# A change to a kernel

A Trainium2 kernel in Tile for eight cores. Each change is traced through the code before it is run; then its result is given, and at the end why.

## The inputs

From the reference program:

~~~python
D_MODEL = 1024
BATCH = 1
SEQ = 256
DEPTH = 2
CHUNK = 64
N_META = 16
SSM_WIDTH = D_MODEL // 2
SSM_GROUP = 16
N_SSM_GROUPS = SSM_WIDTH // SSM_GROUP
SSM_STATE = 64
HEAD_DIM = 64
ATTN_HEADS = (D_MODEL // 2) // HEAD_DIM
ATTN_WIDTH = ATTN_HEADS * HEAD_DIM
Q_BLOCK = 128
D_FF = 2816
N_BRANCH = 2
RMS_EPS = 1e-6
DT_MIN, DT_MAX = 1e-3, 1e-1
IN_WIDTH = SSM_WIDTH + 3 * ATTN_WIDTH + ATTN_HEADS + N_BRANCH * D_MODEL
kernel_name = "hybrid_s5_fox_macaron_meta"
~~~

The reference program's inputs, by name, type and shape, before any split over the cores:

~~~text
x: bfloat16 [1, 256, 1024]
meta: bfloat16 [16, 1024]
g_ffn1: bfloat16 [2, 1024]
w1_gate: bfloat16 [2, 1024, 2816]
w1_up: bfloat16 [2, 1024, 2816]
w1_down: bfloat16 [2, 2816, 1024]
g_mix: bfloat16 [2, 1024]
w_in: bfloat16 [2, 1024, 4104]
b_gate: bfloat16 [2, 2048]
b_f: bfloat16 [2, 8]
ssm_a_re: bfloat16 [2, 32, 64]
ssm_a_im: bfloat16 [2, 32, 64]
ssm_log_dt: bfloat16 [2, 32]
ssm_b_re: bfloat16 [2, 32, 64, 16]
ssm_b_im: bfloat16 [2, 32, 64, 16]
ssm_c_re: bfloat16 [2, 32, 16, 64]
ssm_c_im: bfloat16 [2, 32, 16, 64]
ssm_d: bfloat16 [2, 512]
w_glu: bfloat16 [2, 512, 1024]
w_br_a: bfloat16 [2, 512, 1024]
w_br_b: bfloat16 [2, 512, 1024]
w_o: bfloat16 [2, 1024, 1024]
g_ffn2: bfloat16 [2, 1024]
w2_gate: bfloat16 [2, 1024, 2816]
w2_up: bfloat16 [2, 1024, 2816]
w2_down: bfloat16 [2, 2816, 1024]
g_final: bfloat16 [1024]
~~~

## The kernel

This version passes the check below. Parts that the changes do not touch are left out, as marked.

~~~python
import math
import ml_dtypes
import numpy as np
import concourse.bass as bass
from concourse import mybir
S8 = ("core_a", "core_b", "hbm")
BF = mybir.dt.bfloat16
F32 = mybir.dt.float32
H = mybir.dt.float16
I32 = mybir.dt.int32
AF = mybir.ActivationFunctionType
ALU = mybir.AluOpType
AX = mybir.AxisListType
L = 272
NM = 16
EPS = 1e-6
NEG = -1e30
PRE = 1.0 / 32
def input_shard_spec():
    return {
        "w1_gate": (None, None, S8), "w1_up": (None, None, S8), "w1_down": (None, None, S8),
        "w2_gate": (None, None, S8), "w2_up": (None, None, S8), "w2_down": (None, None, S8),
        "b_f": (None, S8),
        "ssm_a_re": (None, S8, None), "ssm_a_im": (None, S8, None), "ssm_log_dt": (None, S8),
        "ssm_b_re": (None, S8, None, None), "ssm_b_im": (None, S8, None, None),
        "ssm_c_re": (None, S8, None, None), "ssm_c_im": (None, S8, None, None),
        "ssm_d": (None, S8),
        "w_br_a": (None, None, S8), "w_br_b": (None, None, S8), "w_o": (None, None, S8),
    }
class Chunk:
    def __init__(self, name, start, meta):
        self.name = name
        self.start = start
        self.meta = meta
    @property
    def T(self):
        return 128 + self.meta
    def drop_meta(self):
        return Chunk(self.name, self.start + self.meta, 0)
    @property
    def sl(self):
        return slice(self.start, self.start + self.T)
def kernel(tc, ins, outs):
    nc = tc.nc
    from contextlib import ExitStack
    with ExitStack() as es:
        _body(tc, nc, ins, outs, es)
def _body(tc, nc, ins, outs, es):
    per = es.enter_context(tc.sbuf_pool(name="per", bufs=1))
    wk = es.enter_context(tc.sbuf_pool(name="wk", bufs=2))
    psg = es.enter_context(tc.psum_pool(name="psg", bufs=3))
    psd = es.enter_context(tc.psum_pool(name="psd", bufs=2))
    pss = es.enter_context(tc.psum_pool(name="pss", bufs=3))
    V, A, G, PE, SP = nc.vector, nc.scalar, nc.gpsimd, nc.tensor, nc.sync
    cnt = [0]
    def P(shape, dt, name):
        return per.tile(shape, dt, name=name)
    def W(shape, dt, tag, bufs=None):
        cnt[0] += 1
        kw = {} if bufs is None else {"bufs": bufs}
        return wk.tile(shape, dt, name=f"{tag}_{cnt[0]}", tag=tag, **kw)
    def PS(pool, shape, dt, tag):
        cnt[0] += 1
        return pool.tile(shape, dt, name=f"{tag}_{cnt[0]}", tag=tag)
    pid = SP.partition_id()
    SYNC = mybir.DependencyInfo(mybir.DependencyClass.Sync, mybir.DependencyReason.DATA)
    NOSYNC = mybir.DependencyInfo(mybir.DependencyClass.NoSync, mybir.DependencyReason.DATA)
    bulk = []
    depth = [8]
    def load(out, in_):
        d = SP.dma_start(out=out, in_=in_)
        if len(bulk) >= depth[0]:
            tc.add_manual_dep(d.ins, bulk[-depth[0]].name, SYNC, reason="bounded weight prefetch")
        bulk.append(d.ins)
        return d
    cn = np.zeros((128, 566), np.float32)
    ii = np.arange(128)[:, None]
# ... lines 78 to 82 left out
            cn[:, 528 + j * 4 + g] = ((ii[:, 0] // 64) + 2 * j == g)
    for g in range(4):
        cn[:, 536 + g] = (ii[:, 0] // 16 == g)
    cn[:, 540:550] = 16 * np.arange(10)
    cn[:, 550:566] = np.arange(16)
    cdram = nc.inline_tensor(cn.astype(ml_dtypes.bfloat16), name="constblock")
    xt = P([128, 2, 1024], BF, "xt")
    xm = P([16, 1024], BF, "xm")
    xo = P([128, 2, 128], BF, "xo")
    xmo = P([16, 128], BF, "xmo")
    cb = P([128, 566], BF, "cb")
    gst = P([8, 128], BF, "gst")
    A.dma_start(out=cb[:], in_=cdram[:, :])
    SP.dma_start(out=xt[:, 0, :], in_=ins["x"][0, 0:128, :])
    A.dma_start(out=xm[:], in_=ins["meta"][:, :])
    SP.dma_start(out=gst[:], in_=ins["g_ffn1"][0].rearrange("(k p) -> k p", p=128))
    SP.dma_start(out=xt[:, 1, :], in_=ins["x"][0, 128:256, :])
    prm = P([128, 3, 4], BF, "prm")
    bst = P([128, 2, 4, 16], BF, "bst")
    cstt = P([64, 2, 2, 64], BF, "cstt")
    dst = P([64, 2], BF, "dst")
    bfb = P([128, 2], BF, "bfb")
    bg = P([128, 2, 2], BF, "bg")
    gown = P([128, 7], BF, "gown")
    wts = {}
    def own(n):
        return bass.ds(pid * n, n)
    with nc.allow_non_contiguous_dma(reason="small parameter columns"):
        for i, n in enumerate(("ssm_a_re", "ssm_a_im")):
            SP.dma_start(out=prm[:, i, :].rearrange("q (l j) -> q l j", l=2),
                         in_=ins[n].rearrange("l (j g) p -> (g p) l j", g=2))
        for g in range(2):
            SP.dma_start(out=prm[64 * g:64 * g + 64, 2, :].rearrange("q (l j) -> q l j", l=2),
                         in_=ins["ssm_log_dt"].rearrange("l (j g) -> g l j", g=2)[g:g + 1].to_broadcast([64, 2, 2]))
    def load_ffn(l, w):
        kw = {"tag": f"ffw{l}{w}"[:3] + ("X" if (l, w) in ((0, 1), (1, 2)) else f"{l}{w}")}
        g = per.tile([128, 8, 352], BF, name=f"wg{l}{w}", tag="g" + kw["tag"])
        u = per.tile([128, 8, 352], BF, name=f"wu{l}{w}", tag="u" + kw["tag"])
        d = per.tile([118, 8, 3, 128], BF, name=f"wd{l}{w}", tag="d" + kw["tag"])
        gs = ins[f"w{w}_gate"][l].rearrange("(k p) f -> p k f", p=128)
        us = ins[f"w{w}_up"][l].rearrange("(k p) f -> p k f", p=128)
        for k in (0, 4):
            load(g[:, k:k + 4, :], gs[:, k:k + 4, :])
        for k in (0, 4):
            load(u[:, k:k + 4, :], us[:, k:k + 4, :])
        if (l, w) == (0, 1):
            mix_params()
        ds = ins[f"w{w}_down"][l].rearrange("(r q) f -> r q f", r=8)
        for r in (0, 4):
            load(d[0:117, r:r + 4, :, :].rearrange("m r j f -> m r (j f)"),
                 ds[r:r + 4, 0:351, :].rearrange("r (m j) f -> m r (j f)", j=3))
        load(d[117:118, :, 0, :], ds[:, 351:352, :].rearrange("r m f -> m r f"))
        if (l, w) == (0, 1):
            own_params()
        wts[l, w] = (g, u, d)
    def load_mix(l):
        wi = P([128, 8, 513], BF, f"wi{l}")
        src = ins["w_in"][l].rearrange("(k p) f -> p k f", p=128)
        for (o, base, st, n) in ((0, 0, 64, 64), (64, 512, 64, 64), (128, 1024, 64, 64),
                                 (192, 1536, 64, 64), (256, 2048, 1, 1), (257, 2056, 128, 128), (385, 3080, 128, 128)):
            for k in ((0,) if n < 128 else (0, 4)):
                k2 = 8 if n < 128 else k + 4
                load(wi[:, k:k2, o:o + n], src[:, k:k2, bass.ds(pid * st + base, n)])
        wgl = P([64, 8, 128], BF, f"wgl{l}")
        gsrc = ins["w_glu"][l].rearrange("(r p) f -> p r f", p=64)
        load(out=wgl[:, :, 0:64], in_=gsrc[:, :, bass.ds(pid * 64, 64)])
        load(out=wgl[:, :, 64:128], in_=gsrc[:, :, bass.ds(pid * 64 + 512, 64)])
        wbr = P([128, 8, 128], BF, f"wbr{l}")
        load(out=wbr[0:64], in_=ins["w_br_a"][l].rearrange("(r p) f -> p r f", p=64))
        load(out=wbr[64:128], in_=ins["w_br_b"][l].rearrange("(r p) f -> p r f", p=64))
        wo = P([128, 8, 128], BF, f"wo{l}")
        for k in (0, 4):
            load(wo[:, k:k + 4, :], ins["w_o"][l].rearrange("(k p) f -> p k f", p=128)[:, k:k + 4, :])
        wts[l, "m"] = (wi, wgl, wbr, wo)
    def own_params():
        SP.dma_start(out=xo[:], in_=ins["x"][0, :, own(128)].rearrange("(a p) f -> p a f", p=128))
        SP.dma_start(out=xmo[:], in_=ins["meta"][:, own(128)])
        with nc.allow_non_contiguous_dma(reason="small parameter columns"):
            for i, n in enumerate(("g_ffn1", "g_mix", "g_ffn2")):
                SP.dma_start(out=gown[:, 2 * i:2 * i + 2], in_=ins[n][:, own(128)].rearrange("l p -> p l"))
            SP.dma_start(out=gown[:, 6:7], in_=ins["g_final"][own(128)].unsqueeze(1))
    def mix_params():
        with nc.allow_non_contiguous_dma(reason="small parameter columns"):
            for i, n in enumerate(("ssm_b_re", "ssm_b_im")):
                SP.dma_start(out=bst[:, i, :, :], in_=ins[n].rearrange("l (j g) p c -> (g p) (l j) c", g=2))
            for i, n in enumerate(("ssm_c_re", "ssm_c_im")):
                SP.dma_start(out=cstt[:, i, :, :], in_=ins[n].rearrange("l g c p -> (g c) l p"))
            SP.dma_start(out=bfb[:], in_=ins["b_f"].rearrange("l h -> h l").to_broadcast([128, 2]))
            SP.dma_start(out=dst[:], in_=ins["ssm_d"].rearrange("l c -> c l"))
            SP.dma_start(out=bg[:], in_=ins["b_gate"].rearrange("l (h f) -> l h f", h=2)[:, :, own(128)].rearrange("l h p -> p l h"))
# ... lines 173 to 180 left out
    ident = cb[:, 0:128]
    U = cb[:, 128:400]
    maskb = cb[:, 400:528]
    mB = cb[:, 528:536].rearrange("p (j g) -> p j g", j=2)
    mC = cb[0:64, 536:540]
    idf = P([128, 128], F32, "idf")
    G.tensor_copy(idf[:], ident)
    identf = idf[:]
# ... lines 189 to 195 left out
    onesb = P([128, 1], BF, "onesb")
# ... lines 197 to 202 left out
    gcol = P([128, 8], F32, "gcol")
    V.tensor_scalar(out=gcol[:], in0=pt[:], scalar1=PRE, scalar2=None, op0=ALU.mult)
    MAGIC = 12582912.0
    TWO_PI = 6.2831845
    pf = P([128, 3, 4], F32, "pf")
    V.tensor_copy(pf[:], prm[:])
    are, aim = pf[:, 0, :], pf[:, 1, :]
    sp = P([128, 16, 4], F32, "sp")
    dt, lr, mag, th, rn, fr, s1, c1, abr, abi, den, rden, t0, t1, cr, ci = [sp[:, i, :] for i in range(16)]
    A.activation(dt, pf[:, 2, :], AF.Exp)
    V.tensor_tensor(out=lr, in0=are, in1=dt, op=ALU.mult)
    A.activation(mag, lr, AF.Exp)
    V.tensor_tensor(out=th, in0=aim, in1=dt, op=ALU.mult)
    V.tensor_scalar(out=th, in0=th, scalar1=1.0 / (2 * math.pi), scalar2=None, op0=ALU.mult)
    V.tensor_scalar(out=rn, in0=th, scalar1=MAGIC, scalar2=MAGIC, op0=ALU.add, op1=ALU.subtract)
    V.tensor_tensor(out=fr, in0=th, in1=rn, op=ALU.subtract)
# ... lines 219 to 222 left out
    tb0 = P([128, 2, 4, 26], F32, "tb0")
    V.tensor_tensor(out=ang[:, 0], in0=io[:].unsqueeze(1).to_broadcast([128, 4, 26]),
                    in1=fr.unsqueeze(2).to_broadcast([128, 4, 26]), op=ALU.mult)
    V.tensor_scalar(out=angr[:, 0], in0=ang[:, 0], scalar1=MAGIC, scalar2=MAGIC, op0=ALU.add, op1=ALU.subtract)
    V.tensor_tensor(out=ang[:, 0], in0=ang[:, 0], in1=angr[:, 0], op=ALU.subtract)
    V.tensor_scalar(out=ang[:, 1], in0=ang[:, 0], scalar1=0.25, scalar2=None, op0=ALU.add)
    V.tensor_scalar(out=angr[:, 1], in0=ang[:, 1], scalar1=MAGIC, scalar2=MAGIC, op0=ALU.add, op1=ALU.subtract)
    V.tensor_tensor(out=ang[:, 1], in0=ang[:, 1], in1=angr[:, 1], op=ALU.subtract)
    A.activation(tb0[:], ang[:], AF.Sin, scale=TWO_PI)
    magb, cosT, sinT, BT, CT, DT = [], [], [], [], [], []
    h32 = P([128, L], F32, "h32")
    ssA = P([128, 2], F32, "ssA0")
    ssB = P([128, 2], F32, "ssB0")
    V.memset(ssA[:], 0.0)
    V.memset(ssB[:], 0.0)
    junk = W([128, 1024], BF, "junk", 1)
    A.activation(junk[:], xt[:, 0, :], AF.Square, accum_out=ssA[:, 0:1])
    junk2 = W([16, 1024], BF, "junk", 1)
    A.activation(junk2[:], xm[:], AF.Square, accum_out=ssA[0:16, 1:2])
    hA = P([128, 8, 146], H, "hA0")
    hB = P([128, 8, 130], H, "hB0")
    for q in range(2):
        pk = PS(psg, [128, 4, 144], BF, "gu")
# ... lines 246 to 252 left out
    junk3 = W([128, 1024], BF, "junk", 1)
    A.activation(junk3[:], xt[:, 1, :], AF.Square, accum_out=ssB[:, 0:1])
    for q in range(2):
        pk = PS(psd, [128, 4, 128], BF, "dn")
# ... lines 257 to 259 left out
        for k in range(4):
            kk = 4 * q + k
            A.activation(hB[:, kk, 0:128], pk[:, k, :], AF.Copy, scale=gcol[:, kk:kk + 1])
    def own_setup():
        po = PS(pss, [128, L], BF, "sm")
        PE.transpose(po[:, 0:16], xmo[:], ident[0:16, 0:16])
        for a in range(2):
            PE.transpose(po[:, 16 + 128 * a:144 + 128 * a], xo[:, a, :], ident)
        A.copy(h32[:], po[:])
        V.tensor_scalar(out=gof[:], in0=gown[:], scalar1=PRE, scalar2=None, op0=ALU.mult)
        V.tensor_scalar(out=bgf[:], in0=bg[:], scalar1=0.5, scalar2=None, op0=ALU.mult)
        V.tensor_copy(bff[:], bfb[:])
        V.tensor_scalar(out=nbff[:], in0=bff[:], scalar1=-1.0, scalar2=None, op0=ALU.mult)
    gof = P([128, 7], F32, "gof")
    bgf = P([128, 2, 2], F32, "bgf")
    bff = P([128, 2], F32, "bff")
    nbff = P([128, 2], F32, "nbff")
    chA = Chunk("A", 0, NM)
    chB = Chunk("B", NM + 128, 0)
    def build_tables(l):
        mb = P([128, 2, 144], F32, f"magb{l}")
        G.tensor_copy(mb[:], sp[:, 2, 2 * l:2 * l + 2].unsqueeze(2).to_broadcast([128, 2, 144]))
        magb.append(mb)
        sT = P([128, 2, 160], H, f"sinT{l}")
        cT = P([128, 2, 160], H, f"cosT{l}")
        sh = [128, 2, 10, 16]
        q = slice(2 * l, 2 * l + 2)
        sa, ca = [tb0[:, i, q, 0:10].unsqueeze(3).to_broadcast(sh) for i in range(2)]
        sb_, cb_ = [tb0[:, i, q, 10:26].unsqueeze(2).to_broadcast(sh) for i in range(2)]
        for (dst_, p, r, op) in ((sT, (sa, cb_), (ca, sb_), ALU.add), (cT, (ca, cb_), (sa, sb_), ALU.subtract)):
            xa = W(sh, F32, "tabx", 1)
            xb = W(sh, F32, "tabr", 1)
            G.tensor_tensor(out=xa[:], in0=p[0], in1=p[1], op=ALU.mult)
            G.tensor_tensor(out=xb[:], in0=r[0], in1=r[1], op=ALU.mult)
            G.tensor_tensor(out=dst_[:].rearrange("p j (a b) -> p j a b", b=16), in0=xa[:], in1=xb[:], op=op)
        sinT.append(sT)
        cosT.append(cT)
    def ssm_coef():
        V.tensor_tensor(out=abr, in0=mag, in1=tb0[:, 1, :, 11], op=ALU.mult)
        V.tensor_tensor(out=abi, in0=mag, in1=tb0[:, 0, :, 11], op=ALU.mult)
        V.tensor_tensor(out=den, in0=are, in1=are, op=ALU.mult)
        V.tensor_tensor(out=t0, in0=aim, in1=aim, op=ALU.mult)
        V.tensor_tensor(out=den, in0=den, in1=t0, op=ALU.add)
        V.reciprocal(rden, den)
        V.tensor_scalar(out=abr, in0=abr, scalar1=-1.0, scalar2=None, op0=ALU.add)
        V.tensor_tensor(out=t0, in0=abr, in1=are, op=ALU.mult)
        V.tensor_tensor(out=t1, in0=abi, in1=aim, op=ALU.mult)
        V.tensor_tensor(out=t0, in0=t0, in1=t1, op=ALU.add)
        V.tensor_tensor(out=cr, in0=t0, in1=rden, op=ALU.mult)
        V.tensor_tensor(out=t0, in0=abi, in1=are, op=ALU.mult)
        V.tensor_tensor(out=t1, in0=abr, in1=aim, op=ALU.mult)
        V.tensor_tensor(out=t0, in0=t0, in1=t1, op=ALU.subtract)
        V.tensor_tensor(out=ci, in0=t0, in1=rden, op=ALU.mult)
    def build_bcd(l):
        bt = P([64, 2, 2, 128], BF, f"BT{l}")
        pb = PS(pss, [64, 2, 2, 128], BF, "sm")
        for j in range(2):
            cre, cim = sp[:, 14, 2 * l + j:2 * l + j + 1], sp[:, 15, 2 * l + j:2 * l + j + 1]
            b_re, b_im = bst[:, 0, 2 * l + j, :], bst[:, 1, 2 * l + j, :]
            tb = W([128, 2, 16], F32, "tb")
            V.tensor_scalar(out=tb[:, 0, :], in0=b_im, scalar1=cim, scalar2=None, op0=ALU.mult)
            V.scalar_tensor_tensor(out=tb[:, 0, :], in0=b_re, scalar=cre, in1=tb[:, 0, :], op0=ALU.mult, op1=ALU.subtract)
            V.tensor_scalar(out=tb[:, 1, :], in0=b_re, scalar1=cim, scalar2=None, op0=ALU.mult)
            V.scalar_tensor_tensor(out=tb[:, 1, :], in0=b_im, scalar=cre, in1=tb[:, 1, :], op0=ALU.mult, op1=ALU.add)
            for c in range(2):
                bd = W([128, 4, 16], BF, "bd")
                V.tensor_tensor(out=bd[:], in0=tb[:, c, :].unsqueeze(1).to_broadcast([128, 4, 16]),
                                in1=mB[:, j, :].unsqueeze(2).to_broadcast([128, 4, 16]), op=ALU.mult)
                PE.transpose(pb[:, j, c, :], bd[:].rearrange("p g c -> p (g c)"), ident)
        V.tensor_copy(bt[:], pb[:])
        BT.append(bt)
        ct = P([128, 2, 3, 64], BF, f"CT{l}")
        pc = PS(pss, [128, 2, 2, 64], BF, "sm")
        for c in range(2):
            cd = W([64, 4, 64], BF, "cd")
            V.tensor_tensor(out=cd[:], in0=cstt[:, c, l, :].unsqueeze(1).to_broadcast([64, 4, 64]),
                            in1=mC.unsqueeze(2).to_broadcast([64, 4, 64]), op=ALU.mult)
            for j in range(2):
                PE.transpose(pc[:, j, c, :], cd[:, 2 * j:2 * j + 2, :].rearrange("p g c -> p (g c)"), ident[0:64, 0:64])
        V.tensor_copy(ct[:, :, 0, :], pc[:, :, 0, :])
        V.tensor_scalar(out=ct[:, :, 1, :], in0=pc[:, :, 0, :], scalar1=-1.0, scalar2=None, op0=ALU.mult)
        V.tensor_scalar(out=ct[:, :, 2, :], in0=pc[:, :, 1, :], scalar1=-1.0, scalar2=None, op0=ALU.mult)
        CT.append(ct)
        df = W([64, 1], F32, "df")
        V.tensor_copy(df[:], dst[:, l:l + 1])
        dd = P([64, 64], BF, f"DT{l}")
        V.tensor_scalar(out=dd[:], in0=identf[0:64, 0:64], scalar1=df[:, 0:1], scalar2=None, op0=ALU.mult)
        DT.append(dd)
    def rsq(ss, n):
        v = W([128, 1], F32, "nv", 4)[0:n]
        vh = W([128, 1], F32, "nvh", 4)[0:n]
        y = W([128, 1], F32, "ny", 12)[0:n]
        t = W([128, 1], F32, "nt", 4)[0:n]
        V.tensor_scalar(out=v, in0=ss, scalar1=PRE * PRE / 1024, scalar2=EPS * PRE * PRE, op0=ALU.mult, op1=ALU.add)
        V.tensor_scalar(out=vh, in0=ss, scalar1=-0.5 * PRE * PRE / 1024, scalar2=-0.5 * EPS * PRE * PRE, op0=ALU.mult, op1=ALU.add)
        V.tensor_scalar(out=y.bitcast(I32), in0=v.bitcast(I32), scalar1=-0.5, scalar2=1597463007.0, op0=ALU.mult, op1=ALU.add)
        for _ in range(2):
            V.tensor_scalar(out=t, in0=vh, scalar1=y, scalar2=y, op0=ALU.mult, op1=ALU.mult)
            V.scalar_tensor_tensor(out=y, in0=t, scalar=1.5, in1=y, op0=ALU.add, op1=ALU.mult)
        return y
    def rnorm(c, ss):
        return [rsq(ss[0:128, 0:1], 128)] + ([rsq(ss[0:16, 1:2], 16)] if c.meta else [])
    def rdiag(c, y):
        dg = W([128, 128], F32, "dg")
        V.tensor_scalar(out=dg[:], in0=identf, scalar1=y[0], scalar2=None, op0=ALU.mult)
        dm = None
        if c.meta:
            dm = W([16, 16], F32, "dm")
            V.tensor_scalar(out=dm[:], in0=identf[0:16, 0:16], scalar1=y[1], scalar2=None, op0=ALU.mult)
        return dg, dm
    def rrow(c, dd):
        dg, dm = dd
        pr = PS(pss, [128, 144], F32, "sm")
        if c.meta:
            PE.matmul(pr[:, 0:16], onesf[0:16, 0:128], dm[:], start=True, stop=True)
        PE.matmul(pr[:, c.meta:c.T], onesf[:, 0:128], dg[:], start=True, stop=True)
        r = W([128, 144], F32, "rrow", 4)
        A.copy(r[:, 0:c.T], pr[:, 0:c.T])
        return r
    sendbufs = 3
    nsem = [0]
    col = [None]
    def next_sem():
        s = col[0].sems[nsem[0]]
        nsem[0] += 1
        return s
    def gather(dst_t, src, parts):
        s = next_sem()
        inc = col[0].remote_dma_broadcast_einops(dst_t, src, remote_sem=s, repeat="R p f -> S p R f")
        col[0].wait_inc(s, inc, acquire=[dst_t])
    def publish(c, gi, name):
        T = c.T
        pay = W([128, 144], H, "pay", sendbufs)
        V.tensor_scalar(out=pay[:, 0:T], in0=h32[:, c.sl], scalar1=gof[:, gi:gi + 1], scalar2=None, op0=ALU.mult)
        ht = RB[("hm" if name == "hn" else name) + c.name][:, :, 0:T]
        gather(ht, pay[:, 0:T], 128)
        sq = W([128, 144], BF, "sq")
        A.activation(sq[:, 0:T], h32[:, c.sl], AF.Square)
        return ht, sq
    def publish_ss(c, name, sq):
        T = c.T
        p = PS(pss, [128, 2], F32, "sm")
        PE.matmul(p[:, 0:1], sq[:, c.meta:T], onesb[:], start=True, stop=True)
        pc = W([128, 2], BF, "payc", sendbufs)
        if c.meta:
            PE.matmul(p[0:16, 1:2], sq[:, 0:16], onesb[:], start=True, stop=True)
            V.memset(pc[:, 1:2], 0.0)
            V.tensor_copy(pc[0:16, 1:2], p[0:16, 1:2])
            V.tensor_copy(pc[:, 0:1], p[:, 0:1])
        else:
            V.tensor_copy(pc[:], p[:, 0:1].to_broadcast([128, 2]))
        gather(RB["s" + name + c.name][:], pc[:], 128)
    def recv_r(c, sr):
        ncol = 2 if c.meta else 1
        ss = W([128, 2], F32, "ss")
        V.tensor_reduce(out=ss[:, 0:ncol], in_=sr[:, :, 0:ncol].rearrange("p r c -> p c r"), axis=AX.X, op=ALU.add)
        return rnorm(c, ss)
    def ffn(l, w, c, ht, y, gi, name):
        T = c.T
        wg, wu, wd = wts[l, w]
        dd = rdiag(c, y)
        yield
        pgs = []
        rr = None
        for j in range(3):
            m = 118 if j == 0 else 117
            pg = PS(psg, [128, 2, T], F32, "gu")
            if j == 2:
                rr = rrow(c, dd)
            for i, wt in enumerate((wg, wu)):
                for k in range(8):
                    PE.matmul(pg[0:m, i, :], wt[:, k, j:352:3], ht[:, k, 0:T], start=(k == 0), stop=(k == 7))
            pgs.append(pg)
        gps, ts = [], []
        for j in range(4):
            if j < 3:
                m = 118 if j == 0 else 117
                gp = W([128, 144], H, "gp", 3)
                V.tensor_tensor(out=gp[0:m, 0:T], in0=pgs[j][0:m, 0, :], in1=rr[0:m, 0:T], op=ALU.mult)
                t = W([128, 144], H, "th", 3)
                A.activation(t[0:m, 0:T], gp[0:m, 0:T], AF.Tanh, scale=0.5)
                gps.append(gp)
                ts.append(t)
                V.tensor_tensor(out=gp[0:m, 0:T], in0=gp[0:m, 0:T], in1=pgs[j][0:m, 1, :], op=ALU.mult)
            if j > 0:
                q = j - 1
                m = 118 if q == 0 else 117
                act = W([128, 144], H, "act", 6)
                V.scalar_tensor_tensor(out=act[0:m, 0:T], in0=ts[q][0:m, 0:T], scalar=1.0, in1=gps[q][0:m, 0:T], op0=ALU.add, op1=ALU.mult)
                gather(RB[f"ra{q}{c.name}"][0:m, :, 0:T], act[0:m, 0:T], m)
        yield
        pa = PS(psd, [128, T], F32, "dn")
        for j in range(3):
            m = 118 if j == 0 else 117
            for r in range(8):
                PE.matmul(pa[:], wd[0:m, r, j, :], RB[f"ra{j}{c.name}"][0:m, r, 0:T], start=(j + r == 0), stop=(j + r == 9))
            if j == 1:
                yield
        tmp = W([128, 144], F32, "tmp")
        V.tensor_tensor(out=tmp[:, 0:T], in0=pa[:], in1=rr[:, 0:T], op=ALU.mult)
        V.scalar_tensor_tensor(out=h32[:, c.sl], in0=tmp[:, 0:T], scalar=0.25, in1=h32[:, c.sl], op0=ALU.mult, op1=ALU.add)
        if name is None:
            yield
            return None
        ht, sq = publish(c, gi, name)
        yield
        publish_ss(c, name, sq)
        yield
        return ht
    kst, vst, yst = {}, {}, {}
    def mix(l, c, ht, y, st):
        T, o = c.T, (c.meta if l == 1 else 0)
        n = T - o
        wi = wts[l, "m"][0]
        st["o"] = o
        dd = rdiag(c, y)
        pu = PS(psg, [128, T], F32, "gu")
        for k in range(8):
            PE.matmul(pu[0:64, :], wi[:, k, 0:64], ht[:, k, 0:T], start=(k == 0), stop=(k == 7))
        pq = PS(psg, [128, T], F32, "gu")
        for k in range(8):
            PE.matmul(pq[:], wi[:, k, 64:192], ht[:, k, 0:T], start=(k == 0), stop=(k == 7))
        yield
        rr = rrow(c, dd)
        pv = PS(pss, [128, 2, 65], F32, "sm")
        for k in range(8):
            PE.matmul(pv[:, 0, :], ht[:, k, c.meta:T], wi[:, k, 192:257], start=(k == 0), stop=(k == 7))
        if c.meta:
            for k in range(8):
                PE.matmul(pv[0:16, 1, :], ht[:, k, 0:16], wi[:, k, 192:257], start=(k == 0), stop=(k == 7))
        us = W([64, 144], H, "us")
        V.tensor_tensor(out=us[:, 0:T], in0=pu[0:64, :], in1=rr[0:64, 0:T], op=ALU.mult)
        bu = W([128, 2, 2, 144], H, "bu")
        for j in range(2):
            pb = PS(psd, [128, 2, T], F32, "dn")
            for ri in range(2):
                PE.matmul(pb[:, ri, :], BT[l][:, j, ri, :], us[:, 0:T], start=True, stop=True)
            A.copy(bu[:, :, j, 0:T], pb[:])
        yield
        tq = 0 if c.start == 0 else 1
        cs, sn = cosT[l][:, :, tq:tq + T], sinT[l][:, :, tq:tq + T]
        cs2 = cs.unsqueeze(1).to_broadcast([128, 2, 2, T])
        x1 = W([128, 2, 2, 144], H, "x1")
        x2 = W([128, 2, 2, 144], H, "x2")
        V.tensor_tensor(out=x1[:, :, :, 0:T], in0=bu[:, :, :, 0:T], in1=cs2, op=ALU.mult)
        V.tensor_tensor(out=x2[:, 0, :, 0:T], in0=bu[:, 1, :, 0:T], in1=sn, op=ALU.mult)
        V.tensor_tensor(out=x1[:, 0, :, 0:T], in0=x1[:, 0, :, 0:T], in1=x2[:, 0, :, 0:T], op=ALU.add)
        V.tensor_tensor(out=x2[:, 1, :, 0:T], in0=bu[:, 0, :, 0:T], in1=sn, op=ALU.mult)
        V.tensor_tensor(out=x1[:, 1, :, 0:T], in0=x1[:, 1, :, 0:T], in1=x2[:, 1, :, 0:T], op=ALU.subtract)
        fs = []
        for i in range(len(y)):
# ... lines 511 to 527 left out
        V.scalar_tensor_tensor(out=qs[:, 0:T], in0=pq[0:64, :], scalar=0.125, in1=rr[0:64, 0:T], op0=ALU.mult, op1=ALU.mult)
        if l not in kst:
            kst[l] = P([64, L], H, f"k{l}")
        V.tensor_tensor(out=kst[l][:, c.sl], in0=pq[64:128, :], in1=rr[64:128, 0:T], op=ALU.mult)
# ... lines 532 to 546 left out
        py = PS(pss, [64, 144], F32, "sm")
# ... lines 548 to 563 left out
        V.scalar_tensor_tensor(out=y2[:, 0:n], in0=y2[:, 0:n], scalar=1 / 0.044715, in1=py[:, o:T], op0=ALU.add, op1=ALU.mult)
        A.activation(y2[:, 0:n], y2[:, 0:n], AF.Tanh, scale=math.sqrt(2 / math.pi) * 0.044715)
        payy = W([64, 144], H, "payy", sendbufs)
        V.scalar_tensor_tensor(out=payy[:, 0:n], in0=y2[:, 0:n], scalar=1.0, in1=py[:, o:T], op0=ALU.add, op1=ALU.mult)
# ... lines 568 to 587 left out
        V.tensor_tensor(out=gz[:, :, o:T], in0=pgt[:, :, o:T], in1=rr[:, o:T].unsqueeze(1).to_broadcast([128, 2, n]), op=ALU.mult)
# ... lines 589 to 591 left out
        pay = W([128, 144], H, "pay2", sendbufs)
# ... lines 593 to 596 left out
        tiles = []
# ... lines 598 to 623 left out
        for (q0, n, bl), p, sm in zip(tiles, ps_, sms):
# ... lines 625 to 639 left out
        st["pay"] = pay
    def mix_glu(l, c, st, pay):
        n = c.T - st["o"]
        wgl = wts[l, "m"][1]
        pz = PS(psd, [128, 144], F32, "dn")
        for r in range(8):
            mm = PE.matmul(pz[:, 0:n], wgl[:, r, :], st["yr"][:, r, :], start=(r == 0), stop=(r == 7))
        t = W([64, 144], H, "tz")
        A.activation(t[:, 0:n], pz[64:128, 0:n], AF.Tanh, scale=0.25)
        V.scalar_tensor_tensor(out=pay[0:64, 0:n], in0=t[:, 0:n], scalar=1.0, in1=pz[0:64, 0:n], op0=ALU.add, op1=ALU.mult)
        pr = RB[f"pr{c.name}"][:, :, 0:n]
        gather(pr, pay[:, 0:n], 128)
        st["pr"] = pr
    def mix_merge(l, c, st):
        o, T = st["o"], c.T
        n = T - o
        wbr = wts[l, "m"][2]
        pr, gt = st["pr"], st["gt"]
        pa = PS(psd, [128, 144], F32, "dn")
        for r in range(8):
            PE.matmul(pa[:, 0:n], wbr[0:64, r, :], pr[0:64, r, :], start=(r == 0), stop=(r == 7))
        pb = PS(psd, [128, 144], F32, "dn")
        for r in range(8):
            mm = PE.matmul(pb[:, 0:n], wbr[64:128, r, :], pr[64:128, r, :], start=(r == 0), stop=(r == 7))
        m1 = W([128, 144], H, "m1")
        m2 = W([128, 144], H, "m2")
        V.scalar_tensor_tensor(out=m1[:, 0:n], in0=gt[:, 0, o:T], scalar=1.0, in1=pa[:, 0:n], op0=ALU.add, op1=ALU.mult)
        V.scalar_tensor_tensor(out=m2[:, 0:n], in0=gt[:, 1, o:T], scalar=1.0, in1=pb[:, 0:n], op0=ALU.add, op1=ALU.mult)
        pay = W([128, 144], H, "paym", sendbufs)
        V.tensor_tensor(out=pay[:, 0:n], in0=m1[:, 0:n], in1=m2[:, 0:n], op=ALU.add)
        mr = RB[f"mr{c.name}"][:, :, 0:n]
        gather(mr, pay[:, 0:n], 128)
        st["mr"] = mr
    def mix_out(l, c, st):
        n = c.T - st["o"]
        wo = wts[l, "m"][3]
        cc = c.drop_meta() if st["o"] else c
        ph = PS(psd, [128, 144], F32, "dn")
        for k in range(8):
            mm = PE.matmul(ph[:, 0:n], wo[:, k, :], st["mr"][:, k, :], start=(k == 0), stop=(k == 7))
        V.scalar_tensor_tensor(out=h32[:, cc.sl], in0=ph[:, 0:n], scalar=0.125, in1=h32[:, cc.sl], op0=ALU.mult, op1=ALU.add)
        return cc
    prev_fin = {}
    RB = {}
    def rb(name, parts, w, dt=H):
        RB[name] = P([parts, 8, w], dt, name)
    for c in (chA, chB):
        for nm, parts in (("ra0", 118), ("ra1", 117), ("ra2", 117), ("yr", 64), ("pr", 128), ("mr", 128)):
            rb(nm + c.name, parts, max(c.T, 130) if nm == "pr" else c.T)
        for nm in ("hm", "hf"):
            rb(nm + c.name, 128, c.T)
        for nm in ("hm", "hf", "hn"):
            rb("s" + nm + c.name, 128, 2, BF)
    col[0] = es.enter_context(tc.collective(replica_groups=[list(range(8))], shared_outs=[t[:] for t in RB.values()], sems=60))
    def stream(c, ht, ss):
        y = rnorm(c, ss)
        for l in range(2):
            ht = yield from ffn(l, 1, c, ht, y, 2 + l, "hm")
            y = recv_r(c, RB["shm" + c.name])
            st = {}
            if c.name == "B" and l == 0:
                yield
            yield from mix(l, c, ht, y, st)
            yield
            mix_glu(l, c, st, st["pay"])
            yield
            mix_merge(l, c, st)
            yield
            c = mix_out(l, c, st)
            ht, sq = publish(c, 4 + l, "hf")
            yield
            publish_ss(c, "hf", sq)
            yield
            y = recv_r(c, RB["shf" + c.name])
            ht = yield from ffn(l, 2, c, ht, y, 1, "hn" if l == 0 else None)
            if l == 0:
                y = recv_r(c, RB["shn" + c.name])
        final_send(c)
        yield
        final_out(c)
    def final_send(c):
        hg = W([128, 128], H, "hg")
        V.tensor_scalar(out=hg[:], in0=h32[:, c.sl], scalar1=gof[:, 6:7], scalar2=None, op0=ALU.mult)
        sq = W([128, 144], BF, "sq")
        A.activation(sq[:, 0:128], h32[:, c.sl], AF.Square)
        p = PS(pss, [128, 2], F32, "sm")
        PE.matmul(p[:, 0:1], sq[:, 0:128], onesb[:], start=True, stop=True)
        ptt = PS(pss, [128, 128], H, "sm")
        PE.transpose(ptt[:], hg[:], identh)
        pay = W([128, 130], H, "payf", sendbufs)
        A.copy(pay[:, 0:128], ptt[:])
        V.tensor_copy(pay[:, 128:130].bitcast(BF), p[:, 0:1].to_broadcast([128, 2]))
        gather(RB[f"pr{c.name}"][:, :, 0:130], pay[:], 128)
    def final_out(c):
        fr_ = RB[f"pr{c.name}"][:, :, 0:130]
        ss = W([128, 2], F32, "ss")
        V.tensor_reduce(out=ss[:, 0:1], in_=fr_[:, :, 128:129].bitcast(BF).rearrange("p r c -> p c r"), axis=AX.X, op=ALU.add)
        y = rsq(ss[:, 0:1], 128)
        ot = W([128, 8, 128], BF, "rs")
        V.tensor_scalar(out=ot[:], in0=fr_[:, :, 0:128], scalar1=y, scalar2=None, op0=ALU.mult)
        i = 0 if c.name == "A" else 1
        SP.dma_start(out=outs[0][0, 128 * i:128 * i + 128, :].rearrange("t (r f) -> t r f", r=8), in_=ot[:])
    pool_order = tc.manual_schedule(engines={mybir.EngineType.Pool, mybir.EngineType.PE, mybir.EngineType.DVE, mybir.EngineType.Activation})
    streams = [stream(chA, hA, ssA[:]), stream(chB, hB, ssB[:])]
    step = 0
    pool_order.__enter__()
    while streams:
        for g in list(streams):
            try:
                next(g)
            except StopIteration:
                streams.remove(g)
        if step == 1:
            build_tables(0)
            build_tables(1)
            own_setup()
            ssm_coef()
            build_bcd(0)
            build_bcd(1)
        step += 1
    pool_order.__exit__(None, None, None)
~~~

## The check

Each version is built for the chip and then run in the instruction-level simulator with its race detector on. The run must end, and the outputs must be finite and agree with the reference within bounds. A version can fail by a data race, a semaphore race, a deadlock, NaN or inf, wrong values, a read of memory that it has not written, or a refusal by the build. The simulator fills memory that was never written with NaN and refuses most reads of bytes that still belong to an earlier tile. Tile gives a tile its slot at its first write; tiles of one tag take their slots in the order in which the code first writes them, while other ready work may be reordered; a deadlock over slots is found when the kernel is built. The race detector takes semaphore waits and drains, with what follows from them, as order. Queue order serves between TensorE's matmuls and transposes, except in the row-tile case below; on another engine it does not order a compute instruction's write after an earlier compute instruction's read, whatever the distance. It also counts as data races, when nothing orders them, two engines on one PSUM bank and 32-partition quadrant, reads included; two matmuls from different row tiles of one tiling mode into one bank and quadrant; and two Pool instructions in which different Q7 cores both read or both write the same 16 partitions, the cores being counted from each operand's start partition. A wait on an engine's compute instruction covers its earlier compute instructions. Most reads of SBUF or PSUM bytes last written under another tensor's name are refused, padding included.

## Change 1, to the kernel above

~~~diff
--- before.py
+++ after.py
@@ -92,8 +92,8 @@
     xmo = P([16, 128], BF, "xmo")
     cb = P([128, 566], BF, "cb")
     gst = P([8, 128], BF, "gst")
+    SP.dma_start(out=xt[:, 0, :], in_=ins["x"][0, 0:128, :])
     A.dma_start(out=cb[:], in_=cdram[:, :])
-    SP.dma_start(out=xt[:, 0, :], in_=ins["x"][0, 0:128, :])
     A.dma_start(out=xm[:], in_=ins["meta"][:, :])
     SP.dma_start(out=gst[:], in_=ins["g_ffn1"][0].rearrange("(k p) -> k p", p=128))
     SP.dma_start(out=xt[:, 1, :], in_=ins["x"][0, 128:256, :])
@@ -104,16 +104,16 @@
     bfb = P([128, 2], BF, "bfb")
     bg = P([128, 2, 2], BF, "bg")
     gown = P([128, 7], BF, "gown")
+    with nc.allow_non_contiguous_dma(reason="small parameter columns"):
+        for i, n in enumerate(("ssm_a_re", "ssm_a_im")):
+            A.dma_start(out=prm[:, i, :].rearrange("q (l j) -> q l j", l=2),
+                         in_=ins[n].rearrange("l (j g) p -> (g p) l j", g=2))
+        for g in range(2):
+            A.dma_start(out=prm[64 * g:64 * g + 64, 2, :].rearrange("q (l j) -> q l j", l=2),
+                         in_=ins["ssm_log_dt"].rearrange("l (j g) -> g l j", g=2)[g:g + 1].to_broadcast([64, 2, 2]))
     wts = {}
     def own(n):
         return bass.ds(pid * n, n)
-    with nc.allow_non_contiguous_dma(reason="small parameter columns"):
-        for i, n in enumerate(("ssm_a_re", "ssm_a_im")):
-            SP.dma_start(out=prm[:, i, :].rearrange("q (l j) -> q l j", l=2),
-                         in_=ins[n].rearrange("l (j g) p -> (g p) l j", g=2))
-        for g in range(2):
-            SP.dma_start(out=prm[64 * g:64 * g + 64, 2, :].rearrange("q (l j) -> q l j", l=2),
-                         in_=ins["ssm_log_dt"].rearrange("l (j g) -> g l j", g=2)[g:g + 1].to_broadcast([64, 2, 2]))
     def load_ffn(l, w):
         kw = {"tag": f"ffw{l}{w}"[:3] + ("X" if (l, w) in ((0, 1), (1, 2)) else f"{l}{w}")}
         g = per.tile([128, 8, 352], BF, name=f"wg{l}{w}", tag="g" + kw["tag"])
@@ -310,6 +310,134 @@
         V.tensor_tensor(out=t1, in0=abr, in1=aim, op=ALU.mult)
         V.tensor_tensor(out=t0, in0=t0, in1=t1, op=ALU.subtract)
         V.tensor_tensor(out=ci, in0=t0, in1=rden, op=ALU.mult)
+    def build_c():
+        for l in range(2):
+            for c in range(2):
+                cd = P([64, 4, 64], BF, f"cd{l}{c}")
+                G.tensor_tensor(out=cd[:], in0=cstt[:, c, l, :].unsqueeze(1).to_broadcast([64, 4, 64]),
+                                in1=mC.unsqueeze(2).to_broadcast([64, 4, 64]), op=ALU.mult)
+                cds[l, c] = cd
+    def build_b():
+        sh = [128, 4, 16]
+        b_re, b_im = bst[:, 0], bst[:, 1]
+        cre, cim = [sp[:, i, :].unsqueeze(2).to_broadcast(sh) for i in (14, 15)]
+        tb = P([128, 2, 4, 16], F32, "tbb")
+        tu = P([128, 2, 4, 16], F32, "tbu")
+        V.tensor_tensor(out=tb[:, 0], in0=b_re, in1=cre, op=ALU.mult)
+        V.tensor_tensor(out=tu[:, 0], in0=b_im, in1=cim, op=ALU.mult)
+        V.tensor_tensor(out=tb[:, 1], in0=b_re, in1=cim, op=ALU.mult)
+        V.tensor_tensor(out=tu[:, 1], in0=b_im, in1=cre, op=ALU.mult)
+        V.tensor_tensor(out=tb[:, 0], in0=tb[:, 0], in1=tu[:, 0], op=ALU.subtract)
+        V.tensor_tensor(out=tb[:, 1], in0=tb[:, 1], in1=tu[:, 1], op=ALU.add)
+        for l in range(2):
+            for c in range(2):
+                bd = P([128, 2, 4, 16], BF, f"bd{l}{c}")
+                V.tensor_tensor(out=bd[:], in0=tb[:, c, 2 * l:2 * l + 2, :].unsqueeze(2).to_broadcast([128, 2, 4, 16]),
+                                in1=mB.unsqueeze(3).to_broadcast([128, 2, 4, 16]), op=ALU.mult)
+                bds[l, c] = bd
+    def build_bcd(l):
+        bt = P([64, 2, 2, 128], BF, f"BT{l}")
+        pb = PS(pss, [64, 2, 2, 128], BF, "sm")
+        for j in range(2):
+            for c in range(2):
+                PE.transpose(pb[:, j, c, :], bds[l, c][:, j].rearrange("p g c -> p (g c)"), ident)
+        A.copy(bt[:], pb[:])
+        BT.append(bt)
+        ct = P([128, 2, 3, 64], BF, f"CT{l}")
+        pc = PS(pss, [128, 2, 2, 64], BF, "sm")
+        for c in range(2):
+            for j in range(2):
+                PE.transpose(pc[:, j, c, :], cds[l, c][:, 2 * j:2 * j + 2, :].rearrange("p g c -> p (g c)"), ident[0:64, 0:64])
+        A.copy(ct[:, :, 0, :], pc[:, :, 0, :])
+        A.mul(ct[:, :, 1, :], pc[:, :, 0, :], -1.0)
+        A.mul(ct[:, :, 2, :], pc[:, :, 1, :], -1.0)
+        CT.append(ct)
+        dd = P([64, 64], BF, f"DT{l}")
+        df = W([64, 1], F32, "df")
+        V.tensor_copy(df[:], dst[:, l:l + 1])
+        V.tensor_scalar(out=dd[:], in0=identf[0:64, 0:64], scalar1=df[:, 0:1], scalar2=None, op0=ALU.mult)
+        DT.append(dd)
+    cds, bds = {}, {}
+    h32 = P([128, L], F32, "h32")
+    ssA = P([128, 2], F32, "ssA0")
+    ssB = P([128, 2], F32, "ssB0")
+    V.memset(ssA[:], 0.0)
+    V.memset(ssB[:], 0.0)
+    junk = W([128, 1024], BF, "junk", 1)
+    A.activation(junk[:], xt[:, 0, :], AF.Square, accum_out=ssA[:, 0:1])
+    junk2 = W([16, 1024], BF, "junk", 1)
+    A.activation(junk2[:], xm[:], AF.Square, accum_out=ssA[0:16, 1:2])
+    hA = P([128, 8, 146], H, "hA0")
+    hB = P([128, 8, 130], H, "hB0")
+    for q in range(2):
+        pk = PS(psg, [128, 4, 144], BF, "gu")
+        for k in range(4):
+            ks = slice(128 * (4 * q + k), 128 * (4 * q + k) + 128)
+            PE.transpose(pk[:, k, 0:16], xm[:, ks], ident[0:16, 0:16])
+            PE.transpose(pk[:, k, 16:144], xt[:, 0, ks], ident)
+        for k in range(4):
+            kk = 4 * q + k
+            V.tensor_scalar(out=hA[:, kk, 0:144], in0=pk[:, k, :], scalar1=gcol[:, kk:kk + 1], scalar2=None, op0=ALU.mult)
+    junk3 = W([128, 1024], BF, "junk", 1)
+    A.activation(junk3[:], xt[:, 1, :], AF.Square, accum_out=ssB[:, 0:1])
+    for q in range(2):
+        pk = PS(psd, [128, 4, 128], BF, "dn")
+        for k in range(4):
+            ks = slice(128 * (4 * q + k), 128 * (4 * q + k) + 128)
+            PE.transpose(pk[:, k, :], xt[:, 1, ks], ident)
+        for k in range(4):
+            kk = 4 * q + k
+            A.activation(hB[:, kk, 0:128], pk[:, k, :], AF.Copy, scale=gcol[:, kk:kk + 1])
+    def own_setup():
+        po = PS(pss, [128, L], BF, "sm")
+        PE.transpose(po[:, 0:16], xmo[:], ident[0:16, 0:16])
+        for a in range(2):
+            PE.transpose(po[:, 16 + 128 * a:144 + 128 * a], xo[:, a, :], ident)
+        A.copy(h32[:], po[:])
+        V.tensor_scalar(out=gof[:], in0=gown[:], scalar1=PRE, scalar2=None, op0=ALU.mult)
+        V.tensor_scalar(out=bgf[:], in0=bg[:], scalar1=0.5, scalar2=None, op0=ALU.mult)
+        V.tensor_copy(bff[:], bfb[:])
+        V.tensor_scalar(out=nbff[:], in0=bff[:], scalar1=-1.0, scalar2=None, op0=ALU.mult)
+    gof = P([128, 7], F32, "gof")
+    bgf = P([128, 2, 2], F32, "bgf")
+    bff = P([128, 2], F32, "bff")
+    nbff = P([128, 2], F32, "nbff")
+    chA = Chunk("A", 0, NM)
+    chB = Chunk("B", NM + 128, 0)
+    def build_tables(l):
+        mb = P([128, 2, 144], F32, f"magb{l}")
+        G.tensor_copy(mb[:], sp[:, 2, 2 * l:2 * l + 2].unsqueeze(2).to_broadcast([128, 2, 144]))
+        magb.append(mb)
+        sT = P([128, 2, 160], H, f"sinT{l}")
+        cT = P([128, 2, 160], H, f"cosT{l}")
+        sh = [128, 2, 10, 16]
+        q = slice(2 * l, 2 * l + 2)
+        sa, ca = [tb0[:, i, q, 0:10].unsqueeze(3).to_broadcast(sh) for i in range(2)]
+        sb_, cb_ = [tb0[:, i, q, 10:26].unsqueeze(2).to_broadcast(sh) for i in range(2)]
+        for (dst_, p, r, op) in ((sT, (sa, cb_), (ca, sb_), ALU.add), (cT, (ca, cb_), (sa, sb_), ALU.subtract)):
+            xa = W(sh, F32, "tabx", 1)
+            xb = W(sh, F32, "tabr", 1)
+            G.tensor_tensor(out=xa[:], in0=p[0], in1=p[1], op=ALU.mult)
+            G.tensor_tensor(out=xb[:], in0=r[0], in1=r[1], op=ALU.mult)
+            G.tensor_tensor(out=dst_[:].rearrange("p j (a b) -> p j a b", b=16), in0=xa[:], in1=xb[:], op=op)
+        sinT.append(sT)
+        cosT.append(cT)
+    def ssm_coef():
+        V.tensor_tensor(out=abr, in0=mag, in1=tb0[:, 1, :, 11], op=ALU.mult)
+        V.tensor_tensor(out=abi, in0=mag, in1=tb0[:, 0, :, 11], op=ALU.mult)
+        V.tensor_tensor(out=den, in0=are, in1=are, op=ALU.mult)
+        V.tensor_tensor(out=t0, in0=aim, in1=aim, op=ALU.mult)
+        V.tensor_tensor(out=den, in0=den, in1=t0, op=ALU.add)
+        V.reciprocal(rden, den)
+        V.tensor_scalar(out=abr, in0=abr, scalar1=-1.0, scalar2=None, op0=ALU.add)
+        V.tensor_tensor(out=t0, in0=abr, in1=are, op=ALU.mult)
+        V.tensor_tensor(out=t1, in0=abi, in1=aim, op=ALU.mult)
+        V.tensor_tensor(out=t0, in0=t0, in1=t1, op=ALU.add)
+        V.tensor_tensor(out=cr, in0=t0, in1=rden, op=ALU.mult)
+        V.tensor_tensor(out=t0, in0=abi, in1=are, op=ALU.mult)
+        V.tensor_tensor(out=t1, in0=abr, in1=aim, op=ALU.mult)
+        V.tensor_tensor(out=t0, in0=t0, in1=t1, op=ALU.subtract)
+        V.tensor_tensor(out=ci, in0=t0, in1=rden, op=ALU.mult)
     def build_bcd(l):
         bt = P([64, 2, 2, 128], BF, f"BT{l}")
         pb = PS(pss, [64, 2, 2, 128], BF, "sm")
@@ -345,20 +473,21 @@
         dd = P([64, 64], BF, f"DT{l}")
         V.tensor_scalar(out=dd[:], in0=identf[0:64, 0:64], scalar1=df[:, 0:1], scalar2=None, op0=ALU.mult)
         DT.append(dd)
-    def rsq(ss, n):
-        v = W([128, 1], F32, "nv", 4)[0:n]
-        vh = W([128, 1], F32, "nvh", 4)[0:n]
-        y = W([128, 1], F32, "ny", 12)[0:n]
-        t = W([128, 1], F32, "nt", 4)[0:n]
-        V.tensor_scalar(out=v, in0=ss, scalar1=PRE * PRE / 1024, scalar2=EPS * PRE * PRE, op0=ALU.mult, op1=ALU.add)
-        V.tensor_scalar(out=vh, in0=ss, scalar1=-0.5 * PRE * PRE / 1024, scalar2=-0.5 * EPS * PRE * PRE, op0=ALU.mult, op1=ALU.add)
-        V.tensor_scalar(out=y.bitcast(I32), in0=v.bitcast(I32), scalar1=-0.5, scalar2=1597463007.0, op0=ALU.mult, op1=ALU.add)
+    SSM_, SSA_ = PRE * PRE / 1024, EPS * PRE * PRE
+    def rsq(cols):
+        vh, y, t = [[W([128, 1], F32, q, 16 if q == "ny" else 4)[0:n] for _, n in cols] for q in ("nvh", "ny", "nt")]
+        for i, (v, n) in enumerate(cols):
+            V.tensor_scalar(out=y[i].bitcast(I32), in0=v.bitcast(I32), scalar1=-0.5, scalar2=1597463007.0, op0=ALU.mult, op1=ALU.add)
+        for i, (v, n) in enumerate(cols):
+            V.tensor_scalar(out=vh[i], in0=v, scalar1=-0.5, scalar2=None, op0=ALU.mult)
         for _ in range(2):
-            V.tensor_scalar(out=t, in0=vh, scalar1=y, scalar2=y, op0=ALU.mult, op1=ALU.mult)
-            V.scalar_tensor_tensor(out=y, in0=t, scalar=1.5, in1=y, op0=ALU.add, op1=ALU.mult)
+            for i in range(len(cols)):
+                V.tensor_scalar(out=t[i], in0=vh[i], scalar1=y[i], scalar2=y[i], op0=ALU.mult, op1=ALU.mult)
+            for i in range(len(cols)):
+                V.scalar_tensor_tensor(out=y[i], in0=t[i], scalar=1.5, in1=y[i], op0=ALU.add, op1=ALU.mult)
         return y
     def rnorm(c, ss):
-        return [rsq(ss[0:128, 0:1], 128)] + ([rsq(ss[0:16, 1:2], 16)] if c.meta else [])
+        return rsq([(ss[0:128, 0:1], 128)] + ([(ss[0:16, 1:2], 16)] if c.meta else []))
     def rdiag(c, y):
         dg = W([128, 128], F32, "dg")
         V.tensor_scalar(out=dg[:], in0=identf, scalar1=y[0], scalar2=None, op0=ALU.mult)
@@ -404,21 +533,27 @@
         if c.meta:
             PE.matmul(p[0:16, 1:2], sq[:, 0:16], onesb[:], start=True, stop=True)
             V.memset(pc[:, 1:2], 0.0)
-            V.tensor_copy(pc[0:16, 1:2], p[0:16, 1:2])
-            V.tensor_copy(pc[:, 0:1], p[:, 0:1])
+            V.tensor_scalar(out=pc[0:16, 1:2], in0=p[0:16, 1:2], scalar1=SSM_, scalar2=SSA_ / 8, op0=ALU.mult, op1=ALU.add)
+            V.tensor_scalar(out=pc[:, 0:1], in0=p[:, 0:1], scalar1=SSM_, scalar2=SSA_ / 8, op0=ALU.mult, op1=ALU.add)
         else:
-            V.tensor_copy(pc[:], p[:, 0:1].to_broadcast([128, 2]))
+            V.tensor_scalar(out=pc[:], in0=p[:, 0:1].to_broadcast([128, 2]), scalar1=SSM_, scalar2=SSA_ / 8, op0=ALU.mult, op1=ALU.add)
         gather(RB["s" + name + c.name][:], pc[:], 128)
     def recv_r(c, sr):
         ncol = 2 if c.meta else 1
         ss = W([128, 2], F32, "ss")
         V.tensor_reduce(out=ss[:, 0:ncol], in_=sr[:, :, 0:ncol].rearrange("p r c -> p c r"), axis=AX.X, op=ALU.add)
         return rnorm(c, ss)
+    def fill(n):
+        f = PS(pss, [1, 512], F32, "sm")
+        for _ in range(n):
+            PE.matmul(f[:], onesb[:], cb[:, 0:512], start=True, stop=True)
     def ffn(l, w, c, ht, y, gi, name):
         T = c.T
         wg, wu, wd = wts[l, w]
         dd = rdiag(c, y)
         yield
+        if c.name == "A":
+            fill(12 if (l, w) == (0, 1) else 6)
         pgs = []
         rr = None
         for j in range(3):
@@ -430,7 +565,7 @@
                 for k in range(8):
                     PE.matmul(pg[0:m, i, :], wt[:, k, j:352:3], ht[:, k, 0:T], start=(k == 0), stop=(k == 7))
             pgs.append(pg)
-        gps, ts = [], []
+        gas, ts = [], []
         for j in range(4):
             if j < 3:
                 m = 118 if j == 0 else 117
@@ -438,14 +573,15 @@
                 V.tensor_tensor(out=gp[0:m, 0:T], in0=pgs[j][0:m, 0, :], in1=rr[0:m, 0:T], op=ALU.mult)
                 t = W([128, 144], H, "th", 3)
                 A.activation(t[0:m, 0:T], gp[0:m, 0:T], AF.Tanh, scale=0.5)
-                gps.append(gp)
                 ts.append(t)
-                V.tensor_tensor(out=gp[0:m, 0:T], in0=gp[0:m, 0:T], in1=pgs[j][0:m, 1, :], op=ALU.mult)
+                ga = W([128, 144], H, "ga", 3)
+                V.tensor_tensor(out=ga[0:m, 0:T], in0=gp[0:m, 0:T], in1=pgs[j][0:m, 1, :], op=ALU.mult)
+                gas.append(ga)
             if j > 0:
                 q = j - 1
                 m = 118 if q == 0 else 117
                 act = W([128, 144], H, "act", 6)
-                V.scalar_tensor_tensor(out=act[0:m, 0:T], in0=ts[q][0:m, 0:T], scalar=1.0, in1=gps[q][0:m, 0:T], op0=ALU.add, op1=ALU.mult)
+                V.scalar_tensor_tensor(out=act[0:m, 0:T], in0=ts[q][0:m, 0:T], scalar=1.0, in1=gas[q][0:m, 0:T], op0=ALU.add, op1=ALU.mult)
                 gather(RB[f"ra{q}{c.name}"][0:m, :, 0:T], act[0:m, 0:T], m)
         yield
         pa = PS(psd, [128, T], F32, "dn")
@@ -454,6 +590,8 @@
             for r in range(8):
                 PE.matmul(pa[:], wd[0:m, r, j, :], RB[f"ra{j}{c.name}"][0:m, r, 0:T], start=(j + r == 0), stop=(j + r == 9))
             if j == 1:
+                if c.name == "B":
+                    fill(4)
                 yield
         tmp = W([128, 144], F32, "tmp")
         V.tensor_tensor(out=tmp[:, 0:T], in0=pa[:], in1=rr[:, 0:T], op=ALU.mult)
@@ -692,15 +830,18 @@
             rb("s" + nm + c.name, 128, 2, BF)
     col[0] = es.enter_context(tc.collective(replica_groups=[list(range(8))], shared_outs=[t[:] for t in RB.values()], sems=60))
     def stream(c, ht, ss):
+        V.tensor_scalar(out=ss, in0=ss, scalar1=SSM_, scalar2=SSA_, op0=ALU.mult, op1=ALU.add)
         y = rnorm(c, ss)
         for l in range(2):
             ht = yield from ffn(l, 1, c, ht, y, 2 + l, "hm")
             y = recv_r(c, RB["shm" + c.name])
             st = {}
-            if c.name == "B" and l == 0:
+            if c.name == "B":
                 yield
             yield from mix(l, c, ht, y, st)
             yield
+            if c.name == "A":
+                yield
             mix_glu(l, c, st, st["pay"])
             yield
             mix_merge(l, c, st)
@@ -728,13 +869,13 @@
         PE.transpose(ptt[:], hg[:], identh)
         pay = W([128, 130], H, "payf", sendbufs)
         A.copy(pay[:, 0:128], ptt[:])
-        V.tensor_copy(pay[:, 128:130].bitcast(BF), p[:, 0:1].to_broadcast([128, 2]))
+        V.tensor_scalar(out=pay[:, 128:130].bitcast(BF), in0=p[:, 0:1].to_broadcast([128, 2]), scalar1=SSM_, scalar2=SSA_ / 8, op0=ALU.mult, op1=ALU.add)
         gather(RB[f"pr{c.name}"][:, :, 0:130], pay[:], 128)
     def final_out(c):
         fr_ = RB[f"pr{c.name}"][:, :, 0:130]
         ss = W([128, 2], F32, "ss")
         V.tensor_reduce(out=ss[:, 0:1], in_=fr_[:, :, 128:129].bitcast(BF).rearrange("p r c -> p c r"), axis=AX.X, op=ALU.add)
-        y = rsq(ss[:, 0:1], 128)
+        y = rsq([(ss[:, 0:1], 128)])[0]
         ot = W([128, 8, 128], BF, "rs")
         V.tensor_scalar(out=ot[:], in0=fr_[:, :, 0:128], scalar1=y, scalar2=None, op0=ALU.mult)
         i = 0 if c.name == "A" else 1
@@ -743,18 +884,23 @@
     streams = [stream(chA, hA, ssA[:]), stream(chB, hB, ssB[:])]
     step = 0
     pool_order.__enter__()
+    build_c()
+    build_tables(0)
     while streams:
         for g in list(streams):
+            if step == 1 and g is streams[0]:
+                ssm_coef()
             try:
                 next(g)
             except StopIteration:
                 streams.remove(g)
         if step == 1:
-            build_tables(0)
+            own_setup()
+            build_b()
+        if step == 3:
+            build_bcd(0)
             build_tables(1)
-            own_setup()
-            ssm_coef()
-            build_bcd(0)
+        if step == 12:
             build_bcd(1)
         step += 1
     pool_order.__exit__(None, None, None)
~~~

### Trace

1. Hunks in order.
 - The `xt[:, 0, :]` load now precedes the `cb` load.
 - The four `prm` loads move from SP to A.
 - The large insertion adds `build_c`, `build_b`, a new `build_bcd`, and dicts `cds`, `bds`. It also adds a second copy of the `h32`/`ssA`/`ssB`/`junk`/`hA`/`hB` block, of `own_setup`, `gof`, `bgf`, `bff`, `nbff`, `chA`, `chB`, `build_tables` and `ssm_coef`. The old `build_bcd` stays after it.
 - `rsq` takes a list of columns; tag `nv` goes and `ny` has 16 slots.
 - `publish_ss` and `final_send` scale the sum of squares before sending.
 - `fill` writes a `pss` tile. `ffn` calls it and gets tag `ga`.
 - `stream` scales `ss` and has new yields for A and B.
 - The main loop moves the setup calls.

2. DMA queues. `prm = P([128, 3, 4], BF, "prm")` stands above the moved loads, and A is a queue that can issue DMAs. The loads are plain copies with no cast. The reader `V.tensor_copy(pf[:], prm[:])` comes later and Tile supplies the waits. Nothing here used SP order as completion order.

3. Which `build_bcd` runs? Python binds the last definition, which is the old one: it reads `bst`, `cstt`, `mB`, `mC` and `sp` rows 14 and 15 and makes its own `tb`, `bd` and `cd` tiles. So `cds` and `bds` are written and never read. The inserted version is dead code, and BT, CT and DT get the same values as before.

4. Are the dead producers legal? `build_c` runs on G with SBUF operands only: `cstt[:, c, l, :]` broadcast to [64,4,64], and `mC` from `cb`. `cstt` is loaded by `mix_params`, inside `load_ffn(0, 1)`. The call of that function lies in the left-out lines, but the old code needed the same bytes. Pool waits for a DMA that depends on no Pool work in the printed lines.
 `build_b` reads `sp[:, 14]` and `sp[:, 15]`, written by `ssm_coef` before A's segment at step 1; `build_b` runs at the end of that step. `tb[:, c, 2l:2l+2, :].unsqueeze(2)` is [128,2,1,16] and `mB.unsqueeze(3)` is [128,2,4,1], so both reach [128,2,4,16]. All start at partition 0.

5. The duplicated block. First copies of `ssA`, `ssB`, `hA` and `hB` are written, then the names are rebound to new tiles with the same `name`. Could the second wait for ever on a one-slot tag? Every access to the first copies lies in the first block, before the second copy's first write, so the slots are released. The first `h32`, `gof`, `bgf`, `bff` and `nbff` are never written, and slots are given at first write, so they hold nothing. Closures look names up at call time, so `own_setup`, `publish` and `ffn` all see the second `h32`, and `streams` passes the second `hA`, `hB`, `ssA`, `ssB`. Is each read byte of the second copies rewritten? `hA` gets columns 0:144 for kk 0 to 7 and is read at `0:T` with T = 144; `hB` gets 0:128 and is read at 128. `ssA` and `ssB` are memset first. Whether a repeated name is refused is not shown by the printed lines. The Trainium skill does not say.

6. Space. New tiles: four `cd` of 512 B, four `bd` of 256 B, `tbb` and `tbu` of 512 B, and `ga` 3 × 288 B: about 5 KiB. Should the copies not share slots, about 6 KiB more. The three FFN weight sets are 52,224 B, the two mix sets 28,704 B and the RB tiles near 35,000 B. These large items leave ample room below about 208 KiB.

7. Does `rsq` keep its meaning? Before, v = ss·PRE²/1024 + EPS·PRE². Now each of eight cores sends s·SSM_ + SSA_/8, and the sum over eight gives the same v. Column 1 for A is set to zero and rows 0:16 are overwritten; `rnorm` reads only `ss[0:16, 1:2]`, so zero rows are not used. At the start, `ss` is scaled once with the full SSA_ on locally complete sums, because each core has all 1024 columns of `xt`. The scaled values stay normal in bf16. `final_out` passes `ss[:, 0:1]` unscaled to `rsq`, and `final_send` has scaled it. Then vh = -0.5·v and the Newton steps are the old ones.

8. `rsq` slots. With two columns, two tiles each of `nvh` (4), `ny` (16) and `nt` (4) are live, and `nvh` and `nt` die inside the call. `v.bitcast(I32)` on an F32 column keeps 4 bytes. Only PSUM input is `p` in `publish_ss` and `final_send`, one per instruction, read by V.

9. `ga`. `gp` is read by Tanh and by the multiply, and `ga` is read by `act` one j later. Three of each per chunk in one segment; B's first `ga` needs A's first released by A's j = 1 `act`, which comes earlier in DVE order.

10. `fill`. `PS(pss, [1, 512], F32, "sm")` is 2048 B, exactly one bank. `onesb` is [128,1] and `cb[:, 0:512]` is [128,512], both bf16, so the result is [1,512]. Each matmul has start and stop. The tile has no reader, so its release depends on PE alone. Is the next `sm` user unordered against it? Both are TensorE, where queue order holds except across row tiles. `fill` uses all 128 rows, and a following K=16 or K=64 matmul has another tiling mode, not another row tile of the same mode. Its `first_mm` clears that bank only, and no open group shares it.

11. New yields and PSUM slots. Segments of `ffn`: step 0 rdiag, 1 gu matmuls, 2 down j 0–1, 3 publish, 4 publish_ss. At step 5, A allocates `pu` and `pq` while B only receives. At step 6, A reads `pu` and B allocates its pair: A's `pq` plus two makes three `gu`, which is the slot count. A's extra yield after mix brings the two back level, so `ffn` runs in lockstep. Could both `pu` and `pq` sit in `gu` while the other stream runs `ffn` segment 1? With lockstep no: mix starts after both have left segment 1. In layer 1 the same offset of one recurs. In `ffn`, A and B each hold one `dn` across a yield, which is two of two; nothing else takes `dn` there. `dg` and `sq` hold two each. A's step-1 `fill` meets no `sm` tile held by B.

12. Setup timing. `build_tables(0)` comes before the loop and `own_setup` at the end of step 1; first `h32` and `gof` use is at step 3. `build_bcd(0)` ends step 3; `BT[0]` is first read at step 6. `build_bcd(1)` and BT[1]: at the fewest segments A leaves mix at step 7, publishes at 11 and 12 and starts `ffn` 2 at 13, so layer 1's mix is far beyond step 12. The appends keep order 0, 1. Left-out lines of `mix` can only add steps.

13. Receive buffers and semaphores. Gathers per chunk are 15 + 13 + 1 = 29, so 58 of 60 semaphores. Each stream's own order of gathers and reads is unchanged; only the offset between streams moves, and A and B have separate RB tiles except none shared across names A and B.

14. Weighing. No certain fault was found. The riskiest access is the second `hA`, rewritten under a repeated name. It is closed by `V.tensor_scalar(out=hA[:, kk, 0:144], ...)`, which covers every column read, with the earlier copy already released. What remains is a possible refusal of the repeated names, then a slot wait in the left-out mix lines. A pass is the forecast.

Verdict before the run: it passes the check (chance of passing: 79 in 100).

### Result

The version passed the check.

## Why change 1 passed

A near version deadlocked:

~~~text
concourse.bass_interp.DeadlockException: Deadlock detected!
Tile wd12_216 (needed by I-221, InstDMACopy from kernel.py::71) is waiting for a slot of tag 'dffwX' of pool 'per' (bufs=1); all of that tag's slots are held by wd01_135.
Tile dn_70_727 (needed by I-728, InstMatmult from kernel.py::549) is waiting for a slot of tag 'dn' of pool 'psd' (bufs=2); all of that tag's slots are held by dn_68_693, dn_69_710.
If the tiles on a line above must be live at the same time, raise bufs= for their tag or give some of them another tag.
Core 0, ins I-223, InstDMACopy from kernel.py::71 deadlocked waiting for instruction I-221, InstDMACopy from kernel.py::71 to complete in instruction I-223
[cut]
~~~

From that version to this one:

~~~diff
--- before.py
+++ after.py
@@ -545,5 +545,5 @@
         return rnorm(c, ss)
     def fill(n):
-        f = PS(psd, [1, 512], F32, "dn")
+        f = PS(pss, [1, 512], F32, "sm")
         for _ in range(n):
             PE.matmul(f[:], onesb[:], cb[:, 0:512], start=True, stop=True)
~~~

It holds because `fill(4)` takes a bank from a pool with room. In chunk B's `ffn`, `fill(4)` runs after the `j == 1` matmuls, before the yield. Chunk A has already yielded at the same place, so two `pa` tiles of tag `dn` are open, and `psd` has `bufs=2`. Each `pa` frees only after its `j == 2` matmuls and the `tmp` multiply, which PE and DVE reach later in the fixed order of `tc.manual_schedule`.

The near version wrote `f = PS(psd, [1, 512], F32, "dn")`. Its message shows `dn_70_727` waiting with both slots held by `dn_68_693` and `dn_69_710`. The matmul that needs it stands at `kernel.py::549`, and the hunk header of the diff above places the `PE.matmul` of `fill` on that line. The counter `cnt[0]` rises with every `W` and `PS` call, so the consecutive 68, 69 and 70 are A's `pa`, B's `pa` and B's fill tile. The second numbers 693, 710 and 727 fit this: they lie 17 apart, which is one tile and its 16 matmuls for `j` 0 and 1. The `dffwX` line likely follows from it: `wd01_135` cannot be released while its `j == 2` reads stand behind the fill.

Here `f = PS(pss, [1, 512], F32, "sm")` takes one of the three slots of tag `sm`. Each `rrow` tile `pr`, and in the first `ffn` also `po` of `own_setup`, is emptied by an `A.copy` of the previous step, and A's own fill tile has no reader, so no open `sm` tile waits on work behind the fill. The deciding rule is in the code and message: under this fixed order, a tile whose slots are held until later work of its own queue never gets one.

On a chip. No chip run of this version is shown, and a pass in the simulator leaves that open.

The trace in hindsight. Steps 10 and 11 carry the answer between them, but neither joins it. Step 10 puts the fill tile in `pss`, and step 11 counts `dn` as "two of two". Step 11 checks "A's step-1 `fill`" and leaves out B's `fill(4)`, which runs with both `pa` tiles open, so the riskiest line went untested. Step 14 named the second `hA` instead. The pass settles the doubt in step 5 over repeated tile names, and the `gu` slot wait and unseen `mix` lines of steps 11, 12 and 14. Step 4 rested on an unseen call of `load_ffn`, and the `yr` gather in step 13's count of 29 is not printed.

To carry over. When extra matmuls with their own PSUM tile are put between two interleaved streams under a fixed engine order, count the open tiles of that tag at each call site. Under such a fixed order, a tile whose holders are freed only by later work on the same queue deadlocks the build.
